# Re-keying the interleaved adaptive-modulation columns by the step that consumes them, and reordering their weight loads against the main weight units

A Trainium2 kernel in raw Bass, reviewed for correctness before it was run.

## The reference

~~~python
import jax, jax.numpy as jnp
from jax import lax
import numpy as np
D_MODEL = 1024
BATCH = 1
SEQ = 128
DEPTH = 1
DEC_BATCH = 1
DEC_SEQ = 1024
PAST_LEN = 128
GRID_W = 64
NH = 4
DK = 128
DV = 256
D_A = NH * DV
CHUNK = 64
POOL_WINDOWS = (2, 4, 8, 16)
POOL_GROUP = 128
D_POOL = POOL_GROUP * len(POOL_WINDOWS)
D_FF = 2816
CONV_W = 3
EPS = 1e-6
IN_SIZES = (NH * DK, NH * DK, D_A, D_A, 2 * NH, 2 * NH, D_POOL, D_MODEL, D_MODEL)
IN_COLS = int(sum(IN_SIZES))
IN_SPLIT_POINTS = [int(s) for s in np.cumsum(IN_SIZES)[:-1]]
kernel_name = 'bidir_mlstm_pool_hybrid_diffusion_step'
def _rmsnorm(x, g):
    xf = x.astype(jnp.float32)
    y = xf * lax.rsqrt(jnp.mean(xf * xf, axis=-1, keepdims=True) + EPS)
    return (y * g.astype(jnp.float32)).astype(x.dtype)
def _mlstm_chunked(q, k, v, log_i, log_f, C0, n0, m0):
    B, H, S, _ = q.shape
    nc = S // CHUNK
    qc = q.reshape(B, H, nc, CHUNK, DK)
    kc = k.reshape(B, H, nc, CHUNK, DK)
    vc = v.reshape(B, H, nc, CHUNK, DV)
    li = log_i.reshape(B, H, nc, CHUNK)
    b = jnp.cumsum(log_f.reshape(B, H, nc, CHUNK), axis=-1)
    b_last = b[..., -1]
    w = b_last[..., None] - b + li
    w_max = jnp.max(w, axis=-1)
    ew = jnp.exp(w - w_max[..., None])
    kv_chunk = jnp.einsum('bhcsk,bhcsv->bhckv', kc * ew[..., None], vc)
    n_chunk = jnp.einsum('bhcs,bhcsk->bhck', ew, kc)
    def step(carry, xs):
        C, n, m = carry
        kv_c, n_c, wmax_c, blast_c = xs
        m_new = jnp.maximum(m + blast_c, wmax_c)
        a = jnp.exp(m + blast_c - m_new)
        g = jnp.exp(wmax_c - m_new)
        C_new = a[..., None, None] * C + g[..., None, None] * kv_c
        n_new = a[..., None] * n + g[..., None] * n_c
        return (C_new, n_new, m_new), (C, n, m)
    xs = (jnp.moveaxis(kv_chunk, 2, 0), jnp.moveaxis(n_chunk, 2, 0),
          jnp.moveaxis(w_max, 2, 0), jnp.moveaxis(b_last, 2, 0))
    (Cf, nf, mf), (Cs, ns, ms) = lax.scan(step, (C0, n0, m0), xs)
    Cs = jnp.moveaxis(Cs, 0, 2)
    ns = jnp.moveaxis(ns, 0, 2)
    ms = jnp.moveaxis(ms, 0, 2)
    D = b[..., :, None] - b[..., None, :] + li[..., None, :]
    causal = np.tril(np.ones((CHUNK, CHUNK), dtype=bool))
    D = jnp.where(causal, D, -jnp.inf)
    inter = ms[..., None] + b
    m_t = jnp.maximum(inter, jnp.max(D, axis=-1))
    wts = jnp.exp(D - m_t[..., None])
    sc = jnp.exp(inter - m_t)
    qk = jnp.einsum('bhctk,bhcsk->bhcts', qc, kc) * wts
    num = jnp.einsum('bhcts,bhcsv->bhctv', qk, vc) + sc[..., None] * jnp.einsum('bhctk,bhckv->bhctv', qc, Cs)
    den = jnp.sum(qk, axis=-1) + sc * jnp.einsum('bhctk,bhck->bhct', qc, ns)
    h = num / jnp.maximum(jnp.abs(den), jnp.exp(-m_t))[..., None]
    return h.reshape(B, H, S, DV), (Cf, nf, mf)
def _pool_mixer(u, grid, w_pool, pool_scale):
    B, L, C = u.shape
    rows, cols = grid
    ur = u.astype(jnp.float32).reshape(B, rows, cols, C)
    cs = jnp.concatenate([jnp.zeros((B, rows, 1, C), jnp.float32), jnp.cumsum(ur, axis=2)], axis=2)
    t = np.arange(cols)
    outs = []
    for gi, win in enumerate(POOL_WINDOWS):
        lo = np.clip(t - win // 2, 0, cols)
        hi = np.clip(t + win // 2, 0, cols)
        cnt = (hi - lo).astype(np.float32)[:, None]
        sl = slice(gi * POOL_GROUP, (gi + 1) * POOL_GROUP)
        csg = cs[..., sl]
        mean = (jnp.take(csg, hi, axis=2) - jnp.take(csg, lo, axis=2)) / cnt
        d = mean - ur[..., sl]
        outs.append(jnp.einsum('brtc,cd->brtd', d, w_pool[gi].astype(jnp.float32)))
    y = jnp.concatenate(outs, axis=-1) * pool_scale.astype(jnp.float32)
    return y.reshape(B, L, C).astype(u.dtype)
def _dwconv_rows(h, w, bias, grid):
    B, L, C = h.shape
    rows, cols = grid
    hr = h.reshape(B, rows, cols, C)
    hp = jnp.pad(hr, ((0, 0), (0, 0), (1, 1), (0, 0)))
    out = hp[:, :, 0:cols] * w[0] + hp[:, :, 1:cols + 1] * w[1] + hp[:, :, 2:cols + 2] * w[2] + bias
    return out.reshape(B, L, C)
def _layer(x, cond, C0, n0, m0, grid, p):
    (w_ada, b_ada, g_pre_mix, g_post_mix, g_pre_ffn, g_post_ffn, w_in, b_gates, g_head,
     w_pool, pool_scale, w_br_a, w_br_b, w_out, w_up, conv_w, conv_b, w_down) = p
    B, L, _ = x.shape
    dt = x.dtype
    f32 = jnp.float32
    mod = jnp.dot(jax.nn.silu(cond), w_ada) + b_ada
    sh1, sc1, gt1, sh2, sc2, gt2 = [m[:, None, :] for m in jnp.split(mod, 6, axis=-1)]
    h = _rmsnorm(x, g_pre_mix) * (1 + sc1) + sh1
    z = jnp.einsum('bld,de->ble', h, w_in)
    q, k, v, o, ig, fg, u, ga, gb = jnp.split(z, IN_SPLIT_POINTS, axis=-1)
    qh = q.reshape(B, L, NH, DK).transpose(0, 2, 1, 3).astype(f32) * (DK ** -0.5)
    kh = k.reshape(B, L, NH, DK).transpose(0, 2, 1, 3).astype(f32)
    vh = v.reshape(B, L, NH, DV).transpose(0, 2, 1, 3).astype(f32)
    b_i, b_f = jnp.split(b_gates.astype(f32), 2)
    log_i = (ig.astype(f32) + b_i).reshape(B, L, 2, NH).transpose(2, 0, 3, 1)
    log_f = jax.nn.log_sigmoid(fg.astype(f32) + b_f).reshape(B, L, 2, NH).transpose(2, 0, 3, 1)
    h_f, (Cf, nf, mf) = _mlstm_chunked(qh, kh, vh, log_i[0], log_f[0], C0[:, 0], n0[:, 0], m0[:, 0])
    rev = lambda a: jnp.flip(a, axis=2)
    h_b, (Cb, nb, mb) = _mlstm_chunked(rev(qh), rev(kh), rev(vh), rev(log_i[1]), rev(log_f[1]),
                                       C0[:, 1], n0[:, 1], m0[:, 1])
    hm = h_f + rev(h_b)
    hm = hm * lax.rsqrt(jnp.mean(hm * hm, axis=-1, keepdims=True) + EPS) * g_head.astype(f32)[None, :, None, :]
    hm = hm.transpose(0, 2, 1, 3).reshape(B, L, D_A).astype(dt) * jax.nn.sigmoid(o)
    ya = jnp.einsum('blc,cd->bld', hm, w_br_a)
    yb = jnp.einsum('blc,cd->bld', _pool_mixer(u, grid, w_pool, pool_scale), w_br_b)
    y = jnp.einsum('bld,de->ble', jax.nn.sigmoid(ga) * ya + jax.nn.sigmoid(gb) * yb, w_out)
    x = x + gt1 * _rmsnorm(y, g_post_mix)
    h2 = _rmsnorm(x, g_pre_ffn) * (1 + sc2) + sh2
    up = _dwconv_rows(jnp.einsum('bld,df->blf', h2, w_up), conv_w, conv_b, grid)
    ug, uv = jnp.split(up, 2, axis=-1)
    f = jnp.einsum('blf,fd->bld', jax.nn.gelu(ug) * uv, w_down)
    x = x + gt2 * _rmsnorm(f, g_post_ffn)
    return x, (jnp.stack([Cf, Cb], axis=1), jnp.stack([nf, nb], axis=1), jnp.stack([mf, mb], axis=1))
def setup_inputs(seed: int = 0) -> dict:
    key = jax.random.key(seed)
    ks = jax.random.split(key, 32)
    nrm = lambda kk, shape, s: jax.random.normal(kk, shape, jnp.float32) * s
    gain = lambda kk, shape: 1.0 + 0.05 * jax.random.normal(kk, shape, jnp.float32)
    b_i = -1.0 + 0.1 * jax.random.normal(ks[10], (DEPTH, 2 * NH), jnp.float32)
    b_f = jnp.linspace(3.0, 6.0, 2 * NH, dtype=jnp.float32)[None, :] + 0.1 * jax.random.normal(ks[11], (DEPTH, 2 * NH), jnp.float32)
    return {
        'x_prompt': nrm(ks[0], (BATCH, SEQ, D_MODEL), 1.0),
        'x_sample': nrm(ks[1], (DEC_BATCH, DEC_SEQ, D_MODEL), 1.0),
        'state_C': nrm(ks[2], (DEC_BATCH, DEPTH, 2, NH, DK, DV), DK ** -0.5),
        'state_n': nrm(ks[3], (DEC_BATCH, DEPTH, 2, NH, DK), DK ** -0.5),
        'state_m': nrm(ks[4], (DEC_BATCH, DEPTH, 2, NH), 0.5),
        'c': nrm(ks[5], (DEC_BATCH, D_MODEL), 1.0),
        'c_ctx': nrm(ks[6], (D_MODEL,), 1.0),
        'w_ada': nrm(ks[7], (DEPTH, D_MODEL, 6 * D_MODEL), 0.5 * D_MODEL ** -0.5),
        'b_ada': nrm(ks[8], (DEPTH, 6 * D_MODEL), 0.02),
        'g_pre_mix': gain(ks[9], (DEPTH, D_MODEL)),
        'g_post_mix': gain(ks[12], (DEPTH, D_MODEL)),
        'g_pre_ffn': gain(ks[13], (DEPTH, D_MODEL)),
        'g_post_ffn': gain(ks[14], (DEPTH, D_MODEL)),
        'w_in': nrm(ks[15], (DEPTH, D_MODEL, IN_COLS), D_MODEL ** -0.5),
        'b_gates': jnp.concatenate([b_i, b_f], axis=-1),
        'g_head': gain(ks[16], (DEPTH, NH, DV)),
        'w_pool': nrm(ks[17], (DEPTH, len(POOL_WINDOWS), POOL_GROUP, POOL_GROUP), POOL_GROUP ** -0.5),
        'pool_scale': 1.0 + 0.1 * jax.random.normal(ks[18], (DEPTH, D_POOL), jnp.float32),
        'w_br_a': nrm(ks[19], (DEPTH, D_A, D_MODEL), D_A ** -0.5),
        'w_br_b': nrm(ks[20], (DEPTH, D_POOL, D_MODEL), D_POOL ** -0.5),
        'w_out': nrm(ks[21], (DEPTH, D_MODEL, D_MODEL), D_MODEL ** -0.5),
        'w_up': nrm(ks[22], (DEPTH, D_MODEL, 2 * D_FF), D_MODEL ** -0.5),
        'conv_w': nrm(ks[23], (DEPTH, CONV_W, 2 * D_FF), CONV_W ** -0.5),
        'conv_b': nrm(ks[24], (DEPTH, 2 * D_FF), 0.02),
        'w_down': nrm(ks[25], (DEPTH, D_FF, D_MODEL), D_FF ** -0.5),
    }
def reference(x_prompt, x_sample, state_C, state_n, state_m, c, c_ctx, w_ada, b_ada,
              g_pre_mix, g_post_mix, g_pre_ffn, g_post_ffn, w_in, b_gates, g_head,
              w_pool, pool_scale, w_br_a, w_br_b, w_out, w_up, conv_w, conv_b, w_down):
    Bp, Lp, _ = x_prompt.shape
    Bs, Ls, _ = x_sample.shape
    rows = Ls // GRID_W
    f32 = jnp.float32
    cond_ctx = jnp.broadcast_to(c_ctx[None, :], (Bp, D_MODEL))
    zC = jnp.zeros((Bp, 2, NH, DK, DV), f32)
    zn = jnp.zeros((Bp, 2, NH, DK), f32)
    zm = jnp.zeros((Bp, 2, NH), f32)
    y_p = x_prompt
    y_s = x_sample
    new_C, new_n, new_m = [], [], []
    for l in range(DEPTH):
        p = (w_ada[l], b_ada[l], g_pre_mix[l], g_post_mix[l], g_pre_ffn[l], g_post_ffn[l], w_in[l],
             b_gates[l], g_head[l], w_pool[l], pool_scale[l], w_br_a[l], w_br_b[l], w_out[l],
             w_up[l], conv_w[l], conv_b[l], w_down[l])
        y_p, (Cl, nl, ml) = _layer(y_p, cond_ctx, zC, zn, zm, (1, Lp), p)
        new_C.append(Cl)
        new_n.append(nl)
        new_m.append(ml)
        y_s, _ = _layer(y_s, c, state_C[:, l].astype(f32), state_n[:, l].astype(f32),
                        state_m[:, l].astype(f32), (rows, GRID_W), p)
    new_state_C = jnp.stack(new_C, axis=1).astype(state_C.dtype)
    new_state_n = jnp.stack(new_n, axis=1).astype(state_n.dtype)
    new_state_m = jnp.stack(new_m, axis=1).astype(state_m.dtype)
    return (y_p, y_s, new_state_C, new_state_n, new_state_m)
_drawn_inputs = setup_inputs
def setup_inputs(seed=0):
    import zlib
    import numpy as np
    out = dict(_drawn_inputs(seed))
    spreads = {}
    factors = {'state_C': 8.0,
     'state_n': 8.0,
     'state_m': 8.0,
     'g_post_mix': 3.6,
     'g_pre_ffn': 2.813,
     'g_post_ffn': 3.944,
     'g_head': 6.949,
     'conv_b': 7.567,
     'pool_scale': 2.842}
    for name, (base, spread) in spreads.items():
        noise = np.random.default_rng([zlib.crc32(name.encode()), seed]).standard_normal(out[name].shape)
        drawn = base * np.exp(spread * noise) if base else spread * noise
        out[name] = __import__('jax').numpy.asarray(drawn.astype(out[name].dtype))
    for name, factor in factors.items():
        out[name] = (out[name] * factor).astype(out[name].dtype)
    return out
~~~

## The kernel before

This version passed the check below.

Parts that the change does not touch are left out, as marked.

~~~python
import numpy as np
import concourse.bass as bass
from concourse import mybir
F32 = mybir.dt.float32
F32R = mybir.dt.float32r
BF16 = mybir.dt.bfloat16
ALU = mybir.AluOpType
ACT = mybir.ActivationFunctionType
P = 128
DM = 1024
KD = DM // P
CTX = 128
LAT = 1024
T = CTX + LAT
NT = T // P
NB = 3
BW = T // NB
TB = BW // P
NH = 4
DK = 128
DV = 256
VW = DV + 1
DFF = 2816
NF = DFF // P
NC = NF // 2
ROW = 64
WINDOWS = (2, 4, 8, 16)
EPS = 1e-6
QSCALE = DK ** -0.5
NEG = -1e30
CQ, CK, CV, CO = 0, 512, 1024, 2048
CG, CU, CGA, CGB = 3072, 3088, 3600, 4624
GR = 36
V_BADA, V_GPM, V_GQM, V_GPF, V_GQF, V_GH, V_PS, V_C = 0, 48, 56, 64, 72, 80, 88, 92
V_W0, V_W1, V_W2, V_CB = 108, 152, 196, 240
NV = 284
H_ID, H_SEL, H_MASK, H_POOL = 0, 128, 128 + 8 * 128, 128 + 10 * 128
H_COLS = H_POOL + 8 * 128
# ... lines 39 to 60 left out
def plan():
    rest = [("o", j) for j in range(8)] + [("ga", j) for j in range(8)] + [("gb", j) for j in range(8)]
    mains = [("gates", 0)] + [("u", g) for g in range(4)]
    mains += [("v", 0), ("v", 1), ("q", 0), ("k", 0)]
    seg_start = len(mains)
    for h in range(NH):
        seg = []
        if h + 1 < NH:
            seg += [("v", 2 * h + 2), ("v", 2 * h + 3), ("q", h + 1), ("k", h + 1)]
            seg += rest[:5]
            rest = rest[5:]
        else:
            seg += rest
        mains += seg
    return mains, seg_start
def build(nc, x_prompt, x_sample, state_C, state_n, state_m, c, c_ctx, w_ada, b_ada, g_pre_mix, g_post_mix,
          g_pre_ffn, g_post_ffn, w_in, b_gates, g_head, w_pool, pool_scale, w_br_a, w_br_b, w_out, w_up,
          conv_w, conv_b, w_down, consts, y_prompt, y_sample, new_C, new_n, new_m):
    mains, SEG = plan()
    NM = len(mains)
    POOL_SPLIT = {SEG + NT * (NH - 1) + 5 + n: groups for n, groups in enumerate(((0,), (1,), (2, 3)))}
    NORM_AT = {SEG + NT * (h + 1) + 1: h for h in range(NH - 1)}
    NORM_AT[NM - 1] = NH - 1
    RS = 3
    LS = 5
    ADA0 = 16
    AG = ADA0 * P // 512
    S_BR = NM
    S_YA = S_BR + 8
    S_OUT = S_YA + 8
    S_FF = S_OUT + 8
    n_units = S_FF + 4 + 6 * (NC - 1) + 2
    ADA_AT = {}
    for s in range(1, NM):
        if s - 1 not in NORM_AT and ADA0 + len(ADA_AT) < 48:
            ADA_AT[s] = ADA0 + len(ADA_AT)
    raw_items = []
    for s in range(1, NM):
        raw_items.append(("unit", s))
        if s in ADA_AT:
            raw_items.append(("ada", ADA_AT[s]))
    for s in range(S_BR, S_FF):
        raw_items.append(("unit", s))
    raw_of = {it: n for n, it in enumerate(raw_items)}
    N_FF = len(raw_items)
    def raw_n(s):
        return raw_of[("unit", s)] if s < S_FF else N_FF + s - S_FF
    def pool_steps(m):
        return [(mains[m - 2 + n][1], 1 - n) for n in range(2) if m - 2 + n >= 0 and mains[m - 2 + n][0] == "u"]
    TURN_AT = {SEG + NT * (h + 1) + (5 if h < NH - 2 else 3) + j: (h, j) for h in range(NH - 1) for j in range(2)}
    HG = 2 * (NH - 1)
    loads = []
    for d in range(KD):
        loads += [("gb", d)] + ([("o", d)] if d >= HG else []) + [("hm", d)]
    loads += [("ga", d) for d in range(KD)]
    load_of = {it: w for w, it in enumerate(loads)}
    sigmoids = [it for it in loads if it[0] != "hm"]
    uses = []
    use_of = {}
    for m, (kind, idx) in enumerate(mains):
        if m in TURN_AT:
            h, j = TURN_AT[m]
            use_of[("hm", 2 * h + j)] = len(uses)
            uses.append("hm")
        use_of[("main", m)] = len(uses)
        uses.append(kind)
        for group, step in pool_steps(m):
            use_of[("pool", group, step)] = len(uses)
            uses.append("pool")
        if m and mains[m - 1][0] == "v":
            use_of[("turn", mains[m - 1][1])] = len(uses)
            uses.append("turn")
    for j in range(2):
        use_of[("hm", 2 * (NH - 1) + j)] = len(uses)
        uses.append("hm")
    Q_P1 = 3 * len(uses)
    U_YA = len(uses)
    Q_FF = 3 * (U_YA + 8)
    WO = 5
# ... lines 140 to 166 left out
    R = base[0]
# ... lines 168 to 180 left out
    GS = place("GS", [P, T], F32R)
    YS = place("YS", [P, T], F32R)
# ... lines 183 to 219 left out
    tiles = place("tiles", [P, LS, T], at=LD0)
    assert SC0 + 16 * T == base_of_head1 and SC0 + 48 * T <= LD0 and LD0 + 4 * LS * T <= nc.sbuf_usable_end
    wo_hi = place("wo_hi", [P, WO - 1, 1024], F32R, at=R)
    wo_lo = place("wo_lo", [P, WO - 1, 1024], F32R, at=R + 16384)
# ... lines 224 to 238 left out
    ps = nc.alloc_psum_tensor("ps", [P, 8, 512], F32)
# ... lines 240 to 246 left out
    Z = {k: nc.dram_tensor("z_" + k, (n, P, T), F32, kind="Internal").ap()
         for k, n in (("o", 8), ("ga", 8), ("gb", 8), ("hm", 8), ("pool", 4))}
    x1_dram = nc.dram_tensor("z_x1", (NT, P, DM), F32, kind="Internal").ap()
    S = nc.alloc_semaphore
# ... lines 251 to 290 left out
    def unit_source(s):
        if s < NM:
            kind, idx = mains[s]
            return tile_cols(w_in[0], KD, cols_of[kind] + idx * P), KD
# ... lines 295 to 322 left out
    for it, w in stage_no.items():
        sem = head_stored[w % 2] if it[0] == "hm" and it[1] < HG else stored[w % 2]
        stores[id(sem)] = stores.get(id(sem), 0) + 16
        store_of[it] = (sem, stores[id(sem)])
    staged = list(stage_no)
    ROW_BANK = (0, 1, 2, 6)
    NORM_AFTER = (2, 5, 8)
    def out_bank(t):
        return 2 if t % 2 else 4
    SPLIT_AT = [[S_YA + d + 2] for d in range(5)]
# ... lines 333 to 350 left out
    def free_slot(eng, s):
        if s < RS:
            return
        if s - RS < S_BR:
            eng.wait_ge(done0, unit_done_q(s - RS))
        elif s - RS < S_YA:
            eng.wait_ge(done1, 3 * (s - RS - S_BR + 1))
        elif s < S_OUT:
            eng.wait_ge(done0, 3 * (U_YA + s - RS - S_YA + 1))
        elif s < S_OUT + WO:
            eng.wait_ge(done1, 3 * KD)
        elif s < S_FF:
            eng.wait_ge(done0, 3 * (U_YA + s - S_OUT + 1))
        else:
            eng.wait_ge(ring_read, 1)
    with nc.Block() as block:
        @block.sync
        def _(sp):
# ... lines 369 to 398 left out
            for n, it in enumerate(raw_items):
                if n >= RS:
                    prev = raw_items[n - RS]
                    if prev[0] == "ada":
                        sp.wait_ge(ada_summed, prev[1] - ADA0 + 1)
                    else:
                        sp.wait_ge(lo_ready, prev[1] + 1)
# ... lines 406 to 448 left out
        def _(pool):
# ... lines 450 to 494 left out
            for w, (what, d) in enumerate(loads):
# ... lines 496 to 500 left out
                if w >= LS:
                    last, e = loads[w - LS]
                    if last == "gb":
                        pool.wait_ge(evac1, NB * (e + 1))
                    elif last == "o":
                        pool.wait_ge(head_gated, e - HG + 1)
                    elif last == "hm":
                        pool.wait_ge(tile_used, e + 1)
                    else:
# ... lines 510 to 530 left out
        def _(pe):
# ... lines 532 to 549 left out
            pe.transpose(ps[:, 3, 196:284], vecs[0:88, 2, :], ident[0:88, 0:88]).then_inc(vec_done, 1)
            def ada_sum(a):
                pe.wait_ge(ada_summed, a - ADA0 + 1)
                for cond in range(2):
                    mm = pe.matmul(ps[:, 0, 400 + cond:401 + cond], ada_part[:, cond, :], ones[:, :], start=True, stop=True)
# ... lines 555 to 565 left out
            for g in range(AG):
# ... lines 567 to 570 left out
                mm.then_inc(row_done, 1)
            for a in range(ADA0):
                pe.wait_ge(row_read, a // 4 + 1)
                mm = pe.transpose(ps[:, 7, 2 * a:2 * a + 2], ada_row[:, a // 4, (a % 4) * P:(a % 4 + 1) * P], ident[0:2, 0:2])
            mm.then_inc(ada_used, ADA0)
            pe.wait_ge(x_scaled, TB)
            for k in range(KD):
# ... lines 578 to 612 left out
            def attention_values(h, i, d):
# ... lines 614 to 616 left out
                pe.wait_ge(att_weights, e + 1)
                if i == 0 and d == 0:
                    pe.wait_ge(evac0, 3 * use_of[("turn", 2 * h + 1)] + 3)
                    if h == 0:
                        pe.wait_ge(ones_done, 1)
                if i == 1 and d == 0:
                    pe.wait_ge(state_in, 64 * (h + 1))
                if e or d:
                    pe.wait_ge(att_outputs, 2 * e + d)
                    pe.wait_ge(att_state, 2 * e + d)
                pe.matmul(ps[:, 5 + d, 0:VW], Pt[:, d, :], vaug[v][:, cx, :], start=True, stop=(i == 0))
                if i:
                    pe.matmul(ps[:, 5 + d, 0:VW], qs[:, d, :], Cst[:, d, :], start=False, stop=True)
                pe.matmul(ps[:, 7, 0:VW], k_weighted[:, d, :], vaug[v][:, cx, :], start=True, stop=True).then_inc(att_values, 1)
            def turn(one, q0):
                for b in range(NB):
                    take0(q0 + b)
                    for j in range(TB):
                        mm = one(ps[:, b, j * P:(j + 1) * P], b * TB + j)
                    mm.then_inc(done0, 1)
            def hm_turn(h, j):
                pe.wait_ge(hscaled, h + 1)
                turn(lambda o, t: pe.transpose(o, hm[h % 2][:, t, j * P:(j + 1) * P], ident[:, :]),
                     3 * use_of[("hm", 2 * h + j)])
            for m, (kind, idx) in enumerate(mains):
                seg = m - SEG
                if m in TURN_AT:
                    hm_turn(*TURN_AT[m])
                q0 = 3 * use_of[("main", m)]
                if m == 0:
                    continue
                take0(q0)
                if m - 1 in ADA_AT:
                    ada_sum(ADA_AT[m - 1])
                pe.wait_ge(lo_ready, m + 1)
                for b in range(NB):
                    take0(q0 + b)
                    block_product(ps[:, b, 0:BW], m, b, KD, H_hi, H_lo).then_inc(done0, 1)
                    if seg >= 0:
                        if b == 0:
                            attention_scores(seg // 9, seg % 9)
                        else:
                            attention_values(seg // 9, seg % 9, b - 1)
                for group, step in pool_steps(m):
                    if step == 0:
                        if group == 0:
                            pe.wait_ge(small_in, 16 * 9)
                        pe.wait_ge(evac0, 3 * use_of[("main", m - 1)] + 3)
                        one = lambda o, t: pe.matmul(o, work[group % 2][:, t * P:(t + 1) * P], wpool[:, group, :],
                                                     start=True, stop=True)
                    else:
                        pe.wait_ge(evac0, 3 * use_of[("pool", group, 0)] + 3)
                        one = lambda o, t: pe.matmul(o, mixed[group % 2][:, t * P:(t + 1) * P],
                                                     poolM[:, 2 * group + (t > 0), :], start=True, stop=True)
                    turn(one, 3 * use_of[("pool", group, step)])
                if m and mains[m - 1][0] == "v":
                    vi = mains[m - 1][1]
                    pe.wait_ge(evac0, 3 * use_of[("main", m - 1)] + 3)
                    turn(lambda o, t: pe.transpose(o, work[vi % 2][:, t * P:(t + 1) * P], ident[:, :]),
                         3 * use_of[("turn", vi)])
                if m == 2:
                    pe.wait_ge(gate_rows_ready, 1)
                    for t in range(NT):
                        pe.transpose(ps[:, 3, t * GR:(t + 1) * GR], Gt[6][0:GR, t * P:(t + 1) * P], ident[0:GR, 0:GR])
                    for t in range(NT):
                        mm = pe.transpose(ps[:, 4, t * GR:(t + 1) * GR], Gt[4][0:GR, t * P:(t + 1) * P], ident[0:GR, 0:GR])
                    mm.then_inc(gate_cols_done, 1)
            for d in range(KD):
# ... lines 685 to 689 left out
                for b in range(NB):
                    if b == NB - 1 and d == 0:
                        pe.wait_ge(att_outputs, 2 * NT * NH)
                    if d:
# ... lines 694 to 697 left out
            for d in range(KD):
                s = S_YA + d
                pe.wait_ge(lo_ready, s + 1)
                for b in range(NB):
                    take0(3 * (U_YA + d) + b)
                    r = s % RS
                    for k in range(KD):
                        if d == 0 and b == 0:
                            pe.wait_ge(tile_used, k + 1)
                        w = slice(k * P, (k + 1) * P)
# ... lines 708 to 711 left out
            def out_product(t):
# ... lines 713 to 721 left out
                for n, k in enumerate(order):
# ... lines 723 to 725 left out
                    for x, w, first, last in ((H_hi, whi, True, False), (H_hi, wlo, False, False), (H_lo, whi, False, True)):
                        for hb in range(2):
                            mm = pe.matmul(ps[:, bank + hb, :], x[:, k, tok], w[:, hb * 512:(hb + 1) * 512],
                                           start=(n == 0 and first), stop=(n == KD - 1 and last))
                    if t == NT - 1 and k == KD - 1:
                        mm.then_inc(ring_read, 1)
                    if t - 2 in NORM_AFTER:
# ... lines 733 to 785 left out
            def first_up(half, b, turns):
# ... lines 787 to 792 left out
                for k in range(KD):
                    w = slice(k * P, (k + 1) * P)
                    tok = slice(b * BW, (b + 1) * BW)
                    mm = mm3(ps[:, bank + b, 0:BW], ring_hi[:, r, w], ring_lo[:, r, w], H_hi[:, k, tok],
                             H_lo[:, k, tok], k == 0, k == KD - 1)
                    if turns and k % 2:
                        second_norm(NB - 1, b * KD // 2 + k // 2)
                mm.then_inc(done, 1)
            for half, b in ((0, 0), (0, 1), (1, 0), (1, 1), (0, 2), (1, 2)):
                first_up(half, b, half == 1 and b < NB - 1)
            pe.wait_ge(xt_free, 2 * NB * KD)
            gate_rows(pe, coefG2, 0, 2)
# ... lines 805 to 812 left out
        def _(act):
# ... lines 814 to 826 left out
            def ff_hi(j, i):
# ... lines 828 to 832 left out
                else:
                    p = j - RS
                    if p < 4:
                        if p % 2:
                            act.wait_ge(done1, lin(3 * KD + 3 * (p // 2 + 1), 12, i))
                        else:
                            act.wait_ge(done0, lin(Q_FF + 3 * (p // 2 + 1), 12, i))
                        if p >= 2 and i is not None:
                            act.wait_ge(done2, lin(NT, 36, i))
                    else:
# ... lines 843 to 867 left out
            def norm_evac(src_of, ready, freed, coefA, sh, n0, tile, slots, b, ks=range(KD)):
                for k in ks:
# ... lines 870 to 874 left out
                    for cond, lo, hi in parts:
                        outs = [tile[:, w % slots, lo:hi]]
                        if b and k % 2:
                            outs.append(H_hi[:, k, b * BW + lo:b * BW + hi])
                        for out in outs:
# ... lines 880 to 894 left out
            def evac_copy(q0, dst, scale=None, func=ACT.Copy):
                for b in range(NB):
                    act.wait_ge(done0, q0 + b + 1)
                    out = dst(b)
                    src = ps[:, b, 0:BW]
                    if len(out.shape) == 3:
                        src = src.rearrange("p (t s) -> p t s", s=P)
                    kw_ = {} if scale is None else {"scale": scale}
                    act.activation(out, src, func, **kw_).then_inc(evac0, 1)
            def hm_evac(h, j):
                item = ("hm", 2 * h + j)
                st = stage_slot(item)
                q0 = 3 * use_of[item]
                evac_copy(q0, lambda b: stage[st][:, b * BW:(b + 1) * BW])
                if h == NH - 1:
                    put(item, q0 + 3)
            def sig(what, d):
                w = load_of[(what, d)]
                act.wait_ge(tile_in[w % LS], 16 * (w // LS + 1))
                act.activation(tiles[:, w % LS, :], tiles[:, w % LS, :], ACT.Sigmoid).then_inc(sigmoids_done, 1)
            def hm_norm(h):
                act.wait_ge(att_outputs, 18 * (h + 1))
                for t in range(NT):
                    if t:
                        act.wait_ge(head_squares, NT * h + t)
                    out = ps[:, 7, 0:DV] if h == NH - 1 else Wt[:, :, :].rearrange("p a b -> p (a b)")
                    act.activation(out, hm[h % 2][:, t, :], ACT.Square,
                                   accum_out=hstat[:, 0, t:t + 1]).then_inc(head_squares, 1)
                act.wait_ge(head_roots, 2 * h + 1)
                act.activation(hstat[:, 1, :], hstat[:, 0, :], ACT.Sqrt).then_inc(head_roots, 1)
            hi_split(1)
            for m, (kind, idx) in enumerate(mains):
                seg = m - SEG
                if m in TURN_AT:
                    h, j = TURN_AT[m]
                    hm_evac(h, j)
                    act.wait_ge(o_in[j], 16 * (h + 1))
                    act.activation(work[j][:, :], work[j][:, :], ACT.Sigmoid).then_inc(o_sigmoid, 1)
                hi_split(m + 2)
                q0 = 3 * use_of[("main", m)]
                if m - 1 in ADA_AT:
                    j = ADA_AT[m - 1]
                    act.wait_ge(ada_used, j + 1)
                    act.wait_ge(done0, q0 + 1)
                    act.activation(modT[:, j, :], ps[:, 0, 400:402], ACT.Identity, bias=vT[:, V_BADA + j:V_BADA + j + 1])
                if kind == "gates":
                    act.wait_ge(small_in, 16 * 9)
                    for b in range(NB):
                        tok = slice(b * BW, (b + 1) * BW)
                        act.wait_ge(done0, q0 + b + 1)
                        act.activation(Gt[0][0:GR, tok], ps[0:GR, b, 0:BW], ACT.Identity, bias=gbias[0:GR, 0:1])
                        act.activation(Gt[1][0:GR, tok], ps[64:64 + GR, b, 0:BW], ACT.Identity, bias=gbias[0:GR, 1:2]).then_inc(evac0, 1)
                    act.wait_ge(evac0, q0 + 3)
                    link(act.activation(Gt[2][0:GR, :], Gt[1][0:GR, :], ACT.Abs))
                    link(act.activation(Gt[2][0:GR, :], Gt[2][0:GR, :], ACT.Exp, scale=-1.0))
                    act.activation(Gt[2][0:GR, :], Gt[2][0:GR, :], ACT.Ln, bias=1.0).then_inc(log_f_ready, 1)
                    continue
                if seg >= 0:
                    def exps():
                        h, i = seg // 9, seg % 9
                        e = h * 9 + i
                        cf, cb = (0, 0) if i == 0 else (i, NT - i)
                        act.wait_ge(att_scores, e + 1)
                        if e:
                            act.wait_ge(att_state, 2 * e)
                        for d, cx in ((0, cf), (1, cb)):
                            act.activation(Wt[:, d, :], ps[:, 3, d * P:(d + 1) * P], ACT.Exp, bias=a_tok[:, cx, d, h:h + 1])
                        act.activation(Et[:, :, :], ps[:, 3, 256:512].rearrange("p (a b) -> p a b", b=P), ACT.Exp).then_inc(att_exps, 1)
                else:
                    exps = lambda: None
                if kind == "q":
                    evac_q(act, q0, qT[idx % 2], QSCALE, exps, done0, evac0, ps)
                elif kind == "k":
                    evac_q(act, q0, kT[idx % 2], None, exps, done0, evac0, ps)
                elif kind in ("v", "u"):
                    evac_q(act, q0, work[idx % 2], None, exps, done0, evac0, ps)
                else:
# ... lines 972 to 974 left out
                for group, step in pool_steps(m):
# ... lines 976 to 978 left out
                    else:
# ... lines 980 to 982 left out
                        put(("pool", group), q1 + 3)
                if m and mains[m - 1][0] == "v":
                    vi = mains[m - 1][1]
                    q1 = 3 * use_of[("turn", vi)]
# ... lines 987 to 996 left out
                for g in POOL_SPLIT.get(m, ()):
                    act.wait_ge(pooled_in, 64)
                    act.activation(pT_hi[:, g, :], pF[:, g, :], ACT.Copy).then_inc(pooled_hi_done, 1)
                if m == NM - 1:
                    sig("gb", 0)
                if m in NORM_AT:
                    if m < NM - 1:
                        act.wait_ge(att_weights, seg + 1)
                    hm_norm(NORM_AT[m])
            for d in range(KD):
                hi_split(S_BR + d + 2)
# ... lines 1008 to 1101 left out
        def _(dve):
# ... lines 1103 to 1107 left out
            def sub_hi(out, full, hi):
                return dve.tensor_tensor(out, full, hi.bitcast(F32), ALU.subtract)
            def lo_split(s):
                if s >= S_FF:
                    return ff_lo(s - S_FF, None)
# ... lines 1113 to 1133 left out
            def first_coef():
                dve.wait_ge(ada_used, ADA0)
                link(dve.tensor_tensor(modT[:, 0:ADA0, :], ps[:, 7, 0:2 * ADA0].rearrange("p (a b) -> p a b", b=2),
                                       rows(V_BADA, ADA0), ALU.add))
                dve.scalar_tensor_tensor(out=coefA1[:, :, :], in0=modT[:, 8:16, :], scalar=1.0, in1=rows(V_GPM, KD),
                                         op0=ALU.add, op1=ALU.mult).then_inc(coef1, 1)
            def scale_x(b):
                tiles = slice(b * TB, (b + 1) * TB)
                dve.wait_ge(x_squares, TB * (b + 1))
                dve.tensor_scalar(stat[:, 1, tiles], stat[:, 0, tiles], 1.0 / DM, EPS, ALU.mult, ALU.add).then_inc(x_roots, 1)
                dve.wait_ge(x_roots, 2 * b + 2)
                link(dve.reciprocal(stat[:, 3, tiles], stat[:, 2, tiles]))
                for t in range(b * TB, (b + 1) * TB):
                    dve.tensor_scalar(X0[:, t, :], X0[:, t, :], stat[:, 3, t:t + 1], None, ALU.mult).then_inc(x_scaled, 1)
            for b in range(NB):
                scale_x(b)
            first_coef()
            def norm_split(n0, tile, slots, b, ks=range(KD)):
                for k in ks:
                    w = n0 + b * KD + k
                    dve.wait_ge(xt_free, w + 1)
                    tok = slice(b * BW, (b + 1) * BW)
                    if b == 0 or k % 2 == 0:
                        link(dve.tensor_copy(H_hi[:, k, tok], tile[:, w % slots, :]))
                    sub_hi(H_lo[:, k, tok], tile[:, w % slots, :], H_hi[:, k, tok]).then_inc(h_split_done, 1)
            for b in range(NB):
                norm_split(0, tsc, 4, b)
            dve.wait_ge(consts_in, 32)
            dve.tensor_copy(idbf[:, :], ident[:, :])
            dve.tensor_copy(maskbf[:, :, :], mask32[:, :].rearrange("p (a b) -> p a b", b=P))
            dve.tensor_copy(sel[:, :, :], stage[1][:, 0:8 * P].rearrange("p (a b) -> p a b", b=P))
            def gates():
                dve.memset(Gt[3][0:GR, :], 0.0)
                dve.wait_ge(h_split_done, 24)
                link(dve.memset(Gt[4][0:GR, :], 0.0))
                dve.memset(GS[:, :].bitcast(F32), 0.0)
                dve.memset(YS[:, :].bitcast(F32), 0.0)
                ada_products(ADA_AT[1])
                dve.wait_ge(log_f_ready, 1)
                li, lf, bb, mm_, gg, aa, yy = (Gt[r][0:GR, :] for r in (0, 1, 3, 4, 5, 6, 7))
                link(dve.scalar_tensor_tensor(out=lf, in0=lf, scalar=0.0, in1=Gt[2][0:GR, :], op0=ALU.min, op1=ALU.subtract))
                fwd, bwd = slice(0, 4), slice(32, 36)
                dve.tensor_tensor_scan(Gt[3][fwd, :], reset[fwd, :], Gt[1][fwd, :], 0.0, ALU.mult, ALU.add)
                dve.tensor_tensor_scan(Gt[3][bwd, :][:, ::-1], reset[bwd, :][:, ::-1], Gt[1][bwd, :][:, ::-1], 0.0,
                                       ALU.mult, ALU.add)
                for rw, dr in ((fwd, 1), (bwd, -1)):
                    for lo, hi, init in ((0, CTX, 0.0), (CTX, T, m0t[rw, :])):
                        a = [Gt[r][rw, lo:hi] if dr == 1 else Gt[r][rw, lo:hi][:, ::-1] for r in (4, 1, 0)]
                        ins = dve.tensor_tensor_scan(a[0], a[1], a[2], init, ALU.add, ALU.max)
                link(ins)
                lo_split(3)
                m3 = Gt[4][0:GR, :].rearrange("p (t s) -> p t s", s=P)
                dve.tensor_copy(mprev[fwd, 1:2], m0t[fwd, :])
                dve.tensor_copy(mprev[bwd, NT - 1:NT], m0t[bwd, :])
                dve.tensor_copy(mprev[fwd, 2:NT], m3[fwd, 1:NT - 1, P - 1])
                dve.tensor_copy(mprev[bwd, 1:NT - 1], m3[bwd, 2:NT, 0])
                dve.tensor_tensor(aa, li, bb, ALU.subtract)
                link(dve.tensor_tensor(gg, bb, mm_, ALU.subtract))
                link(dve.tensor_tensor(yy.rearrange("p (t s) -> p t s", s=P), gg.rearrange("p (t s) -> p t s", s=P),
                                       mprev[0:GR, :].unsqueeze(2).to_broadcast([GR, NT, P]), ALU.add))
                dve.tensor_copy(GS[0:GR, :], gg)
                link(dve.tensor_copy(YS[0:GR, :], yy))
                sub_hi(GS[64:64 + GR, :], gg, GS[0:GR, :])
                sub_hi(YS[64:64 + GR, :], yy, YS[0:GR, :]).then_inc(gate_rows_ready, 1)
            def attention_weights(h, i):
                e = h * 9 + i
                tiles = (0, 0) if i == 0 else (i, NT - i)
                v = h % 2
                dve.wait_ge(att_exps, e + 1)
                dve.tensor_tensor(Pt[:, :, :].rearrange("p a b -> p (a b)"), ps[:, 4, 0:256],
# ... lines 1204 to 1212 left out
            def attention_outputs(h, i, d):
# ... lines 1214 to 1229 left out
                link(dve.reciprocal(rec, den))
                if (i == 0 and d == 0) or 1 <= i <= 4:
                    dve.tensor_scalar(hd[:, cx, :], ps[:, 5 + d, 0:DV], rec, None, ALU.mult).then_inc(att_outputs, 1)
                else:
                    dve.scalar_tensor_tensor(out=hd[:, cx, :], in0=ps[:, 5 + d, 0:DV], scalar=rec, in1=hd[:, cx, :],
                                             op0=ALU.mult, op1=ALU.add).then_inc(att_outputs, 1)
            def ada_products(a):
                n = raw_of[("ada", a)]
                dve.wait_ge(landed[n % RS], 16 * (n // RS + 1))
                dve.wait_ge(ada_used, a)
                for k in range(KD):
                    w = raw[:, n % RS, k * P:(k + 1) * P]
                    for cond in range(2):
                        done = (2 * KD - 1) * (a - ADA0) + 2 * k + cond
                        part = ada_part[:, cond, :]
                        if k == 0:
                            ins = dve.tensor_scalar(part, w, condT[:, cond, k:k + 1], None, ALU.mult)
                        else:
                            dve.wait_ge(ada_mac, done - 1)
                            ins = dve.scalar_tensor_tensor(out=part, in0=w, scalar=condT[:, cond, k:k + 1], in1=part,
                                                           op0=ALU.mult, op1=ALU.add)
                        if k == KD - 1 and cond:
                            ins.then_inc(ada_summed, 1)
                        else:
                            ins.then_inc(ada_mac, 1)
            def gate_branch_b(d):
                if d == 4:
                    dve.wait_ge(evac0, Q_P1)
                if d == 6:
                    for item in staged[-2:]:
                        dve.wait_ge(*store_of[item])
                wb = load_of[("gb", d)] % LS
                dve.wait_ge(sigmoids_done, sigmoids.index(("gb", d)) + 1)
                for b in range(NB):
                    tok = slice(b * BW, (b + 1) * BW)
                    dve.wait_ge(done1, 3 * d + b + 1)
                    dve.tensor_tensor(mixF[:, d, tok], ps[:, 3 + b, 0:BW], tiles[:, wb, tok], ALU.mult).then_inc(evac1, 1)
            lo_split(1)
            for m, (kind, idx) in enumerate(mains):
                seg = m - SEG
                if m == 0:
                    lo_split(2)
                    gates()
                elif m > 1:
                    if m in ADA_AT:
                        ada_products(ADA_AT[m])
                    lo_split(m + 2)
                if m == SEG - 4:
                    dve.wait_ge(gate_cols_ready, 1)
                    dve.wait_ge(new_m_stored, 32)
                    dve.memset(vaug[0][:, :, DV:VW], 1.0)
                    dve.memset(vaug[1][:, :, DV:VW], 1.0).then_inc(ones_done, 1)
                if m in TURN_AT:
                    h, j = TURN_AT[m]
                    item = ("hm", 2 * h + j)
                    st = stage[stage_no[item] % 2]
                    dve.wait_ge(o_sigmoid, item[1] + 1)
                    dve.wait_ge(evac0, 3 * use_of[item] + 3)
                    dve.scalar_tensor_tensor(out=st[:, :], in0=st[:, :], scalar=vT[:, V_GH + item[1]:V_GH + item[1] + 1],
                                             in1=work[j][:, :], op0=ALU.mult, op1=ALU.mult).then_inc(head_staged, 1)
                if seg >= 0:
                    h, i = seg // 9, seg % 9
                    attention_weights(h, i)
                    attention_outputs(h, i, 0)
                    attention_outputs(h, i, 1)
                    for g in POOL_SPLIT.get(m, ()):
                        dve.wait_ge(pooled_hi_done, g + 1)
                        sub_hi(pT_lo[:, g, :], pF[:, g, :], pT_hi[:, g, :]).then_inc(pooled_lo_done, 1)
                    if m == NM - 1:
                        gate_branch_b(0)
                    if m in NORM_AT:
                        h = NORM_AT[m]
                        dve.wait_ge(head_squares, NT * (h + 1))
                        dve.tensor_scalar(hstat[:, 0, :], hstat[:, 0, :], 1.0 / DV, EPS, ALU.mult, ALU.add).then_inc(head_roots, 1)
                        dve.wait_ge(head_roots, 2 * h + 2)
                        link(dve.reciprocal(hstat[:, 0, :], hstat[:, 1, :]))
                        for t in range(NT):
                            ins = dve.tensor_scalar(hm[h % 2][:, t, :], hm[h % 2][:, t, :], hstat[:, 0, t:t + 1], None, ALU.mult)
                        ins.then_inc(hscaled, 1)
            dve.wait_ge(evac0, 3 * use_of[("main", NM - 1)] + 3)
            dve.scalar_tensor_tensor(out=coefA2[:, :, :], in0=modT[:, 32:40, :], scalar=1.0, in1=rows(V_GPF, KD),
                                     op0=ALU.add, op1=ALU.mult)
            dve.tensor_tensor(coefG1[:, :, :], modT[:, 16:24, :], rows(V_GQM, KD), ALU.mult)
            dve.tensor_tensor(coefG2[:, :, :], modT[:, 40:48, :], rows(V_GQF, KD), ALU.mult).then_inc(coef2, 1)
            for d in range(KD):
                wh = load_of[("hm", d)]
                if d >= HG:
# ... lines 1317 to 1319 left out
                    dve.scalar_tensor_tensor(out=tiles[:, wh % LS, :], in0=tiles[:, wh % LS, :],
                                             scalar=vT[:, V_GH + d:V_GH + d + 1], in1=tiles[:, wo % LS, :],
                                             op0=ALU.mult, op1=ALU.mult).then_inc(head_gated, 1)
                lo_split(S_BR + d + 2)
                if d + 1 < KD:
                    gate_branch_b(d + 1)
                dve.wait_ge(head_hi_done, d + 1)
                sub_hi(H_lo[:, d, :], tiles[:, wh % LS, :], H_hi[:, d, :]).then_inc(tile_used, 1)
            for d in range(KD):
                for s in SPLIT_AT[d]:
                    lo_split(s)
                wa = load_of[("ga", d)] % LS
                dve.wait_ge(sigmoids_done, sigmoids.index(("ga", d)) + 1)
# ... lines 1333 to 1345 left out
                if d < KD - 1:
                    ins.then_inc(tile_used, 1)
            lo_split(S_OUT + 7)
            for t in range(NT):
                if t == NT - 1:
                    lo_split(S_FF)
                    lo_split(S_FF + 1)
                cond = 0 if t == 0 else 1
                pair = ps[:, out_bank(t):out_bank(t) + 2, :].rearrange("p a b -> p (a b)")
# ... lines 1355 to 1375 left out
            def ff_up_dve(f, e, slot, splits, i, before_last=None):
# ... lines 1377 to 1382 left out
                for half in range(2):
# ... lines 1384 to 1386 left out
                    for b in range(NB):
# ... lines 1388 to 1406 left out
                        else:
# ... lines 1408 to 1411 left out
                            dve.tensor_tensor(conv_v[:, tok], conv_g[:, tok], conv_v[:, tok], ALU.mult).then_inc(conv_value_done, 1)
                            if before_last and b == NB - 1:
                                before_last()
                            dve.wait_ge(feature_hi_done, lin(3 * f + b + 1, 12, i))
# ... lines 1416 to 1453 left out
_INS = ['x_prompt', 'x_sample', 'state_C', 'state_n', 'state_m', 'c', 'c_ctx', 'w_ada', 'b_ada', 'g_pre_mix',
        'g_post_mix', 'g_pre_ffn', 'g_post_ffn', 'w_in', 'b_gates', 'g_head', 'w_pool', 'pool_scale', 'w_br_a',
        'w_br_b', 'w_out', 'w_up', 'conv_w', 'conv_b', 'w_down']
_OUTS = [(1, 128, 1024), (1, 1024, 1024), (1, 1, 2, 4, 128, 256), (1, 1, 2, 4, 128), (1, 1, 2, 4)]
def kernel(**inputs):
# ... lines 1459 to 1462 left out
    for name in _INS:
        a = np.ascontiguousarray(inputs[name])
        arrays[f"in_{name}_dram"] = a
        args.append(nc.dram_tensor(f"in_{name}_dram", a.shape, mybir.dt.from_np(a.dtype), kind="ExternalInput").ap())
    arrays["in_consts_dram"] = shape_constants()
    args.append(nc.dram_tensor("in_consts_dram", (P, H_COLS), F32, kind="ExternalInput").ap())
    for i, shape in enumerate(_OUTS):
        args.append(nc.dram_tensor(f"out_{i}_dram", shape, F32, kind="ExternalOutput").ap())
    build(nc, *args)
    r = _run(nc, [arrays], core_ids=[0])
    return tuple(r.results[0][f"out_{i}_dram"] for i in range(len(_OUTS)))
~~~

## The change

The 32 remaining columns of the `w_ada` product run in the gaps of the main projection steps. DVE forms weighted partial sums, PE reduces them over partitions with `ones`, and ScalarE adds the bias into `modT`. The change keys `ADA_AT` by the step in which PE and ScalarE finish a column, and DVE prepares that column one step earlier. Each column's raw weights now follow a later main unit in `raw_items`, so the three-slot raw ring is filled in the order in which DVE drains it.

~~~diff
--- before.py
+++ after.py
@@ -90,10 +90,10 @@
     S_OUT = S_YA + 8
     S_FF = S_OUT + 8
     n_units = S_FF + 4 + 6 * (NC - 1) + 2
     ADA_AT = {}
-    for s in range(1, NM):
-        if s - 1 not in NORM_AT and ADA0 + len(ADA_AT) < 48:
+    for s in range(2, NM):
+        if s - 2 not in NORM_AT and ADA0 + len(ADA_AT) < 48:
             ADA_AT[s] = ADA0 + len(ADA_AT)
     raw_items = []
     for s in range(1, NM):
         raw_items.append(("unit", s))
@@ -645,10 +645,10 @@
                 q0 = 3 * use_of[("main", m)]
                 if m == 0:
                     continue
                 take0(q0)
-                if m - 1 in ADA_AT:
-                    ada_sum(ADA_AT[m - 1])
+                if m in ADA_AT:
+                    ada_sum(ADA_AT[m])
                 pe.wait_ge(lo_ready, m + 1)
                 for b in range(NB):
                     take0(q0 + b)
                     block_product(ps[:, b, 0:BW], m, b, KD, H_hi, H_lo).then_inc(done0, 1)
@@ -931,10 +931,10 @@
                     act.wait_ge(o_in[j], 16 * (h + 1))
                     act.activation(work[j][:, :], work[j][:, :], ACT.Sigmoid).then_inc(o_sigmoid, 1)
                 hi_split(m + 2)
                 q0 = 3 * use_of[("main", m)]
-                if m - 1 in ADA_AT:
-                    j = ADA_AT[m - 1]
+                if m in ADA_AT:
+                    j = ADA_AT[m]
                     act.wait_ge(ada_used, j + 1)
                     act.wait_ge(done0, q0 + 1)
                     act.activation(modT[:, j, :], ps[:, 0, 400:402], ACT.Identity, bias=vT[:, V_BADA + j:V_BADA + j + 1])
                 if kind == "gates":
@@ -1167,9 +1167,9 @@
                 dve.wait_ge(h_split_done, 24)
                 link(dve.memset(Gt[4][0:GR, :], 0.0))
                 dve.memset(GS[:, :].bitcast(F32), 0.0)
                 dve.memset(YS[:, :].bitcast(F32), 0.0)
-                ada_products(ADA_AT[1])
+                ada_products(ADA_AT[2])
                 dve.wait_ge(log_f_ready, 1)
                 li, lf, bb, mm_, gg, aa, yy = (Gt[r][0:GR, :] for r in (0, 1, 3, 4, 5, 6, 7))
                 link(dve.scalar_tensor_tensor(out=lf, in0=lf, scalar=0.0, in1=Gt[2][0:GR, :], op0=ALU.min, op1=ALU.subtract))
                 fwd, bwd = slice(0, 4), slice(32, 36)
@@ -1269,12 +1269,13 @@
                 seg = m - SEG
                 if m == 0:
                     lo_split(2)
                     gates()
-                elif m > 1:
-                    if m in ADA_AT:
-                        ada_products(ADA_AT[m])
-                    lo_split(m + 2)
+                else:
+                    if m + 1 in ADA_AT:
+                        ada_products(ADA_AT[m + 1])
+                    if m > 1:
+                        lo_split(m + 2)
                 if m == SEG - 4:
                     dve.wait_ge(gate_cols_ready, 1)
                     dve.wait_ge(new_m_stored, 32)
                     dve.memset(vaug[0][:, :, DV:VW], 1.0)
~~~

## The check

The check is the build for the chip, then a run in the instruction-level simulator with its race detector on. The run must end, and the outputs must be finite and agree with the reference within bounds. The ways it can end:

A. it passes
B. a data race: two accesses to the same memory (SBUF, PSUM or DRAM) that nothing orders, a PSUM bank conflict among them
C. a semaphore race: a wait that different increments can meet, or an increment or clear that is not ordered with a wait and can change what the wait sees
D. deadlock or hang: instructions wait on each other for ever, whether the build finds the cycle, the simulator stops, or the run times out
E. NaN or inf turns up in an output or on the way
F. wrong values: finite, but they differ from the reference by more than the check allows
G. a read of memory that was never written or still holds another tile's data, or an access out of bounds
H. the build refuses the kernel: no space, an operand or instruction that the hardware rules do not allow, or a check of the builder such as low-precision accumulation
I. the chip stops the program with an error

## The review, before the run

**Schedule.** `plan()` gives SEG = 9 and NM = 45, with `NORM_AT` at 19, 28, 37 and 44. The old keys were 1..19, 21..28 and 30..34. The new keys are 2..20, 22..29 and 31..35, which is again 32 columns, 16..47. PE and ScalarE still handle the same column at the same step, because old `m - 1 in ADA_AT` equals new `m in ADA_AT`. The last column still lands at step 35, well before `coefG2` reads it. All of this is safe.

**Raw ring.** The order is now unit1 (n=0), unit2 (1), ada16 (2), unit3 (3), ada17 (4), unit4 (5). DVE consumes lo_split(1), lo_split(2), ada16, lo_split(3), then ada17 and lo_split(4). Each reuse waits on item n-3, which is consumed earlier, so there is no cycle and no deadlock.

**DVE calls of `ada_products` (least trust).** Before the change, step 0 did column 16 inside `gates()`, step 1 did nothing (`elif m > 1`), and step 2 did column 17. Now `gates()` calls `ada_products(ADA_AT[2])`, which is column 16. The new `else` branch also runs at m = 1, where `m + 1 in ADA_AT` is true for key 2. Column 16 is therefore computed a second time. The guard `if m > 1` covers only `lo_split`.

The second call has no wait that holds it:
- `landed[2] >= 16` was met by the first load.
- `ada_used >= 16` was met by the initial `mm.then_inc(ada_used, ADA0)`.
- `ada_mac >= done - 1` asks for at most 14, and the first call left 15.

Consequences:
- **Raw slot 2.** The first call raises `ada_summed` to 1. That satisfies SP's `sp.wait_ge(ada_summed, prev[1] - ADA0 + 1)` for n = 5, so the unit4 DMA may write slot 2 while DVE is still in the rest of `gates()`. At m = 1 the second call reads `raw[:, 2, ...]` again. Nothing orders that read with the DMA write.
- **`ada_part`.** PE's `ada_sum(16)` waits only for `ada_summed >= 1`. It may read `ada_part` while the second call rewrites it.
- **DVE chain.** The accumulation `in1=part` depends on the `ada_mac` waits, which are stale in the second call. The Trainium skill's page "VectorE: DVE Perf Modes" says the drain does not make a same-engine read after write safe. This chain is therefore unguarded too.
- **Every later column.** `ada_summed` is one too high from here on. After column a-1 is formed it equals a-15, exactly what PE waits for on column a. For column 17, PE waits for 2, which the repeat already supplies. PE can read before or during DVE's write, and SP can refill a column's raw slot one call early. `ada_mac` also stays 15 ahead, so all later chains lose their guard.

**Semaphore race?** `ada_summed` and `ada_mac` are raised by DVE alone, in program order. The n = 5 increment of `landed[2]` comes causally after all 16 increments of n = 2. The repeated call's waits are met too early, but not ambiguously, so the memory conflict is the more likely report.

**Hang?** Counts are too high, never too low, so no wait starves.

**Values.** Without a detector, some `modT` columns would be stale or mixed with unit4 weights. They would be finite but wrong. The detector should stop the run first.

**Other checks.** `ps[:, 0, 400:402]` lies outside the 384-column block product, and its order against `take0(q0)` and ScalarE's `done0 >= q0 + 1` is unchanged. Shapes and dtypes are unchanged. No new buffer is read before it is written, because column 16 is formed once before the repeat. Allocation is untouched.

Chances: A 3%, B 84%, C 6%, D 1%, E 1%, F 4%, G 1%, H 0%, I 0%.

Forecast: B.

## The result

The version failed with a data race.

~~~text
RaceCondition: Single-core race (core 0)
READ(raw_65) without proper synchronization with prior op WRITE(raw_65) that updates landed2 to 32, but this READ only waited on landed2 >= 16. The prior op is SDMA packets on HWDGE queue of SP (qSPDynamicHW) engines 0,1,2,3,4,5,6,7,8,9,10,11,12,13,14,15 (#33 on engine 0).
Prior Instruction I-176 :  SP DMACopy wait:S[ada_summed]>=1 out=[dt.float32@raw_65_set+2048:[[3072, 128], [128, 8], [1, 128]]] in=[dt.float32@in_w_in_dram_set+3472:[[5648, 128], [722944, 8], [1, 128]]] queue=qSPDynamicHW mode=Copy oob_is_err=True cce_op=AluOpType.bypass single_packet=False ant_dge_precooked=True  update:S[landed2]+=16
Current Instruction I-10730 : DVE TensorScalarPtr wait:S[ada_used]>=16 out=[dt.float32@ada_part_90_set:[[256, 128], [1, 128]]] in=[dt.float32@raw_65_set+2048:[[3072, 128], [1, 128]], dt.float32@condT_52_set:[[16, 128], [1, 1]]] op0=AluOpType.mult reverse0=False op1=AluOpType.bypass reverse1=False apply_transpose=False is_tensor_scalar_addr=False is_scalar_tensor_tensor=False is_tensor_tensor_scan=False negate_second_output=False  update:S[ada_mac]++1
~~~

## The repair

A later version passed the same check. Against the failing version:

~~~diff
--- before.py
+++ after.py
@@ -1264,23 +1264,22 @@
                     tok = slice(b * BW, (b + 1) * BW)
                     dve.wait_ge(done1, 3 * d + b + 1)
                     dve.tensor_tensor(mixF[:, d, tok], ps[:, 3 + b, 0:BW], tiles[:, wb, tok], ALU.mult).then_inc(evac1, 1)
             lo_split(1)
             for m, (kind, idx) in enumerate(mains):
                 seg = m - SEG
                 if m == 0:
                     lo_split(2)
                     gates()
-                else:
+                elif m > 1:
                     if m + 1 in ADA_AT:
                         ada_products(ADA_AT[m + 1])
-                    if m > 1:
-                        lo_split(m + 2)
+                    lo_split(m + 2)
                 if m == SEG - 4:
                     dve.wait_ge(gate_cols_ready, 1)
                     dve.wait_ge(new_m_stored, 32)
                     dve.memset(vaug[0][:, :, DV:VW], 1.0)
                     dve.memset(vaug[1][:, :, DV:VW], 1.0).then_inc(ones_done, 1)
                 if m in TURN_AT:
                     h, j = TURN_AT[m]
                     item = ("hm", 2 * h + j)
                     st = stage[stage_no[item] % 2]
~~~

## Why

**Fault.** DVE forms adaptive-modulation column 16 twice. After the change `gates()`, which runs in trip m = 0, calls `ada_products(ADA_AT[2])`, and `ADA_AT[2]` is 16. The loop's new branch is a plain `else:` that also runs at m = 1. There `if m + 1 in ADA_AT:` tests key 2 and calls `ada_products(ADA_AT[2])` again.

Before the change, `elif m > 1:` skipped trip 1 entirely, because `gates()` had already done that trip's column and `lo_split(3)`. The new `if m > 1:` keeps the skip for `lo_split` only.

**Arithmetic of the message.**
- `raw_items` begins unit 1 (n = 0), unit 2 (1), column 16 (2), unit 3 (3), column 17 (4), unit 4 (5). With RS = 3, column 16 and unit 4 share slot 2.
- The reported bytes start at element 2048 of a 3072-element row, which is slot 2. The DMA source offset 3472 is CU + 3 · 128, which is `("u", 3)` in `mains[4]`, so the DMA is unit 4.
- `dve.wait_ge(landed[n % RS], 16 * (n // RS + 1))` gives 16 for n = 2. The load for n = 5 raises the same semaphore to 32.
- The read carries `ada_used>=16`, from `dve.wait_ge(ada_used, a)`, so a = 16. It multiplies weight block 0 by column 0 of `condT` without an addend, so it is the first product of the call.

**Order of events.**
1. The first call ends by raising `ada_summed` to 1.
2. That meets SP's wait for n = 5, `ada_summed>=1`, and unit 4 is written over slot 2.
3. The second call's first product reads slot 2. Its waits, `landed2 >= 16` and `ada_used >= 16`, were met long before and do not cover the new write.

The read cannot belong to the first call, because the DMA waits for the last instruction of that call.

**Repair.** The line that cures it is `elif m > 1:` in place of `else:`. Column 16 is then formed only in `gates()`, and each key k from 3 on is served once, at trip k − 1, which is 2 or later. Removing the inner `if m > 1:` and moving `lo_split(m + 2)` left changes nothing, since the outer condition now says the same.

This is a cure and not a silencing: no wait is loosened or added, and the superfluous reads and increments are gone. It also sets two counts right. With the repeat, `ada_summed` would run one ahead and `ada_mac` fifteen ahead of what the later waits assume.

**Not settled.** The run stopped at the first conflict. Whether PE would read `ada_part` too early for column 16 or a later one, and how far the outputs would stray, is not run.

## On a chip

The hazard is there too, though whether it changes the outputs depends on timing that was not run: by the code, nothing keeps the unit 4 DMA from filling slot 2 before or during the second read, so the repeat could form column 16 from `w_in` weights while PE has yet to read it, and PE's `ada_summed` waits for later columns could pass one call early. The Trainium skill's overview page says that engines are ordered only by semaphores and that unsynchronised access to the same memory is a real hazard. No chip run is shown.

## The review in hindsight

The forecast was right in letter, cause and place. The deciding step was to evaluate the new branch at the small trips: "The new `else` branch also runs at m = 1, where `m + 1 in ADA_AT` is true for key 2." It then tested each wait of the repeated call with numbers and named the very pair later reported: the n = 5 load into slot 2, released by `ada_summed`, against a read that asks only for `landed[2] >= 16`.

One side point is right but needs a limit. The review calls the accumulation chain unguarded, since its waits are stale and a drain does not make a same-engine read after write safe. The loop alternates `cond`, so one DVE operation stands between each write of a `part` and the chain's next read of it, and the same skill page says that one intervening operation removed the stale read it measured. The waits are indeed stale, but harm on the chip from that chain does not follow from the page.

## What to carry to other kernels

When a loop's work is shifted by one trip and a first item is done ahead of the loop, list which trip handles each key, above all for the first two or three trips, and check that each is handled exactly once. A repeated call for the same item finds already met all its monotonic semaphore waits whose targets are computed from that item, so those waits give it no protection against anything issued since the first call, and it leaves the counts it raises too high for the later items' waits that are computed in the same way. In a ring, also ask what the first call's completion releases, because a refill of the same slot may already be under way when the repeat reads it.
